# A change to a kernel

A Trainium2 kernel in Tile for eight cores. Each change is traced through the code before it is run; then its result is given, and at the end why.

## The reference

~~~python
import jax, jax.numpy as jnp
from jax import lax
import numpy as np
D_MODEL = 2048
BATCH = 1
SEQ = 256
DEPTH = 2
N_MIXERS = 2
GLA_HEADS = 4
GLA_DK = D_MODEL // 2
GLA_DV = D_MODEL
GLA_DK_HEAD = GLA_DK // GLA_HEADS
GLA_DV_HEAD = GLA_DV // GLA_HEADS
GLA_RANK = 16
GLA_TAU = 16.0
GLA_CHUNK = 64
FOX_HEADS = 16
FOX_HEAD_DIM = D_MODEL // FOX_HEADS
FOX_Q_BLOCK = 128
D_FF = 5632
CONV_WIDTH = 3
NORM_EPS = 1e-6
MOD_SCALE = 0.1
kernel_name = "hybrid_gla_fox_convffn_adaln"
def rmsnorm(x, gain):
    xf = x.astype(jnp.float32)
    xf = xf * lax.rsqrt(jnp.mean(xf * xf, axis=-1, keepdims=True) + NORM_EPS)
    return xf.astype(x.dtype) * gain
def gla_mixer(h, w_in, w_gate, b_gate, g_norm, w_out):
    bsz, seq, _ = h.shape
    n_chunks = seq // GLA_CHUNK
    proj = h @ w_in
    q, k, v, r, a = jnp.split(
        proj, [GLA_DK, 2 * GLA_DK, 2 * GLA_DK + GLA_DV, 2 * GLA_DK + 2 * GLA_DV], axis=-1)
    log_alpha = jax.nn.log_sigmoid((a @ w_gate + b_gate).astype(jnp.float32)) / GLA_TAU
    def chunks(t):
        return t.astype(jnp.float32).reshape(
            bsz, n_chunks, GLA_CHUNK, GLA_HEADS, -1).transpose(0, 3, 1, 2, 4)
    q = chunks(q) * (GLA_DK_HEAD ** -0.5)
    k = chunks(k)
    v = chunks(v)
    b = jnp.cumsum(chunks(log_alpha), axis=3)
    q_dec = q * jnp.exp(b)
    k_inv = k * jnp.exp(-b)
    causal = jnp.tril(jnp.ones((GLA_CHUNK, GLA_CHUNK), dtype=bool))
    attn = jnp.where(causal, jnp.einsum('bhnck,bhnsk->bhncs', q_dec, k_inv), 0.0)
    o_intra = jnp.einsum('bhncs,bhnsv->bhncv', attn, v)
    b_last = b[:, :, :, -1:, :]
    k_end = k * jnp.exp(b_last - b)
    chunk_decay = jnp.exp(b_last[:, :, :, 0, :])
    def step(state, xs):
        qd, kd, vv, dec = xs
        o = jnp.einsum('bhck,bhkv->bhcv', qd, state)
        state = dec[..., None] * state + jnp.einsum('bhck,bhcv->bhkv', kd, vv)
        return state, o
    state0 = jnp.zeros((bsz, GLA_HEADS, GLA_DK_HEAD, GLA_DV_HEAD), jnp.float32)
    xs = tuple(jnp.moveaxis(t, 2, 0) for t in (q_dec, k_end, v, chunk_decay))
    _, o_inter = lax.scan(step, state0, xs)
    o = o_intra + jnp.moveaxis(o_inter, 0, 2)
    o = o.transpose(0, 2, 3, 1, 4).reshape(bsz, seq, GLA_HEADS, GLA_DV_HEAD)
    o = rmsnorm(o, g_norm.reshape(GLA_HEADS, GLA_DV_HEAD).astype(jnp.float32))
    o = o.reshape(bsz, seq, GLA_DV).astype(h.dtype) * jax.nn.silu(r)
    return o @ w_out
def fox_mixer(h, w_in, b_f, q_gain, k_gain, w_out):
    bsz, seq, _ = h.shape
    proj = h @ w_in
    q, k, v, og, fl = jnp.split(proj, [D_MODEL, 2 * D_MODEL, 3 * D_MODEL, 4 * D_MODEL], axis=-1)
    q = rmsnorm(q.reshape(bsz, seq, FOX_HEADS, FOX_HEAD_DIM), q_gain) * (FOX_HEAD_DIM ** -0.5)
    k = rmsnorm(k.reshape(bsz, seq, FOX_HEADS, FOX_HEAD_DIM), k_gain)
    v = v.reshape(bsz, seq, FOX_HEADS, FOX_HEAD_DIM)
    q, k, v = (t.transpose(0, 2, 1, 3) for t in (q, k, v))
    log_f = jax.nn.log_sigmoid((fl + b_f).astype(jnp.float32))
    cum = jnp.cumsum(log_f, axis=1).transpose(0, 2, 1)
    n_blocks = seq // FOX_Q_BLOCK
    q_blocks = q.reshape(bsz, FOX_HEADS, n_blocks, FOX_Q_BLOCK, FOX_HEAD_DIM).transpose(2, 0, 1, 3, 4)
    cum_blocks = cum.reshape(bsz, FOX_HEADS, n_blocks, FOX_Q_BLOCK).transpose(2, 0, 1, 3)
    key_pos = jnp.arange(seq)
    def attend(args):
        qb, cb, blk = args
        q_pos = blk * FOX_Q_BLOCK + jnp.arange(FOX_Q_BLOCK)
        logits = (jnp.einsum('bhqd,bhkd->bhqk', qb, k).astype(jnp.float32)
                  + cb[..., None] - cum[:, :, None, :])
        logits = jnp.where(key_pos[None, :] <= q_pos[:, None], logits, -jnp.inf)
        p = jax.nn.softmax(logits, axis=-1)
        return jnp.einsum('bhqk,bhkd->bhqd', p.astype(v.dtype), v)
    o = lax.map(attend, (q_blocks, cum_blocks, jnp.arange(n_blocks)))
    o = o.transpose(1, 0, 3, 2, 4).reshape(bsz, seq, D_MODEL)
    o = o * jax.nn.sigmoid(og)
    return o @ w_out
def conv_ffn(h, w_up, conv_w, conv_b, w_down):
    u = h @ w_up
    u = lax.conv_general_dilated(
        u, conv_w[:, None, :].astype(u.dtype), window_strides=(1,),
        padding=[(CONV_WIDTH - 1, 0)], dimension_numbers=('NWC', 'WIO', 'NWC'),
        feature_group_count=2 * D_FF) + conv_b
    gate, val = jnp.split(u, 2, axis=-1)
    return (jax.nn.silu(gate) * val) @ w_down
def setup_float32(seed: int = 0) -> dict:
    key = jax.random.key(0)
    ks = jax.random.split(key, 24)
    n_gla = (DEPTH + 1) // 2
    n_fox = DEPTH // 2
    f32 = jnp.float32
    def w(k, shape, fan_in, scale=1.0):
        return (scale * fan_in ** -0.5) * jax.random.normal(k, shape, f32)
    def gain(k, shape):
        return 1.0 + 0.05 * jax.random.normal(k, shape, f32)
    gla_in = 2 * GLA_DK + 2 * GLA_DV + GLA_RANK
    fox_in = 4 * D_MODEL + FOX_HEADS
    return {
        "x": jax.random.normal(ks[0], (BATCH, SEQ, D_MODEL), f32),
        "c": jax.random.normal(ks[1], (BATCH, D_MODEL), f32),
        "w_mod": w(ks[2], (DEPTH, D_MODEL, 6 * D_MODEL), D_MODEL, MOD_SCALE),
        "b_mod": 0.02 * jax.random.normal(ks[3], (DEPTH, 6 * D_MODEL), f32),
        "norm_mix": gain(ks[4], (DEPTH, D_MODEL)),
        "norm_ffn": gain(ks[5], (DEPTH, D_MODEL)),
        "gla_w_in": w(ks[6], (n_gla, D_MODEL, gla_in), D_MODEL),
        "gla_w_gate": w(ks[7], (n_gla, GLA_RANK, GLA_DK), GLA_RANK),
        "gla_b_gate": 0.1 * jax.random.normal(ks[8], (n_gla, GLA_DK), f32),
        "gla_norm": gain(ks[9], (n_gla, GLA_DV)),
        "gla_w_out": w(ks[10], (n_gla, GLA_DV, D_MODEL), GLA_DV),
        "fox_w_in": w(ks[11], (n_fox, D_MODEL, fox_in), D_MODEL),
        "fox_b_f": 3.0 + 0.5 * jax.random.normal(ks[12], (n_fox, FOX_HEADS), f32),
        "fox_q_norm": gain(ks[13], (n_fox, FOX_HEAD_DIM)),
        "fox_k_norm": gain(ks[14], (n_fox, FOX_HEAD_DIM)),
        "fox_w_out": w(ks[15], (n_fox, D_MODEL, D_MODEL), D_MODEL),
        "ffn_w_up": w(ks[16], (DEPTH, D_MODEL, 2 * D_FF), D_MODEL),
        "ffn_conv_w": w(ks[17], (DEPTH, CONV_WIDTH, 2 * D_FF), CONV_WIDTH),
        "ffn_conv_b": 0.02 * jax.random.normal(ks[18], (DEPTH, 2 * D_FF), f32),
        "ffn_w_down": w(ks[19], (DEPTH, D_FF, D_MODEL), D_FF),
        "norm_final": gain(ks[20], (D_MODEL,)),
    }
def reference_float32(x, c, w_mod, b_mod, norm_mix, norm_ffn,
              gla_w_in, gla_w_gate, gla_b_gate, gla_norm, gla_w_out,
              fox_w_in, fox_b_f, fox_q_norm, fox_k_norm, fox_w_out,
              ffn_w_up, ffn_conv_w, ffn_conv_b, ffn_w_down, norm_final):
    cond = jax.nn.silu(c)
    for i in range(DEPTH):
        mod = (cond @ w_mod[i] + b_mod[i])[:, None, :]
        sh_m, sc_m, g_m, sh_f, sc_f, g_f = jnp.split(mod, 6, axis=-1)
        h = rmsnorm(x, norm_mix[i]) * (1.0 + sc_m) + sh_m
        j = i // N_MIXERS
        if i % N_MIXERS == 0:
            y = gla_mixer(h, gla_w_in[j], gla_w_gate[j], gla_b_gate[j], gla_norm[j], gla_w_out[j])
        else:
            y = fox_mixer(h, fox_w_in[j], fox_b_f[j], fox_q_norm[j], fox_k_norm[j], fox_w_out[j])
        x = x + (1.0 + g_m) * y
        h = rmsnorm(x, norm_ffn[i]) * (1.0 + sc_f) + sh_f
        x = x + (1.0 + g_f) * conv_ffn(h, ffn_w_up[i], ffn_conv_w[i], ffn_conv_b[i], ffn_w_down[i])
    return rmsnorm(x, norm_final)
_drawn_inputs = setup_float32
def setup_float32(seed=0):
    import zlib
    import numpy as np
    out = dict(_drawn_inputs(seed))
    spreads = {}
    factors = {'fox_q_norm': 8.0, 'fox_k_norm': 8.0, 'ffn_conv_b': 3.043}
    for name, (base, spread) in spreads.items():
        noise = np.random.default_rng([zlib.crc32(name.encode()), seed]).standard_normal(out[name].shape)
        drawn = base * np.exp(spread * noise) if base else spread * noise
        out[name] = __import__('jax').numpy.asarray(drawn.astype(out[name].dtype))
    for name, factor in factors.items():
        out[name] = (out[name] * factor).astype(out[name].dtype)
    return out
def setup_inputs():
    return {k: jnp.asarray(v).astype(jnp.bfloat16) for k, v in setup_float32(0).items()}
def reference(**inputs):
    out = reference_float32(**{k: v.astype(jnp.float32) for k, v in inputs.items()})
    return jax.tree.map(lambda v: v.astype(jnp.bfloat16), out)
~~~

## The kernel

This version passes the check below. Parts that the changes do not touch are left out, as marked.

~~~python
import numpy as np
import ml_dtypes
from concourse import mybir, bass
F32 = mybir.dt.float32
BF = mybir.dt.bfloat16
AF = mybir.ActivationFunctionType
OP = mybir.AluOpType
ALL8 = ("core_a", "core_b", "hbm")
HEAD4 = ("core_a", "core_b")
EPS = 1e-6
GROUPS = [list(range(8))]
T = 128
def input_shard_spec():
    return {
# ... lines 15 to 23 left out
        "fox_b_f": (None, ALL8),
# ... lines 25 to 30 left out
        return self.tile[k]
class Thread:
    def __init__(self, gen, prio):
# ... lines 34 to 40 stand in the diff
        self.wd = []
        self.t = 0.0
        self.ev = {}
        self.free_banks = list(range(self.NB))
        self.pool_free = self.dma_free = 0.0
        self.W, self.slot, self.cnt = {}, {}, {}
    def drive(self, threads):
        while threads:
            best, nxt = None, None
            for th in threads:
                w = th.cond()
                if w is None:
                    continue
                if w <= self.t:
                    if best is None or th.prio < best.prio:
                        best = th
                elif nxt is None or w < nxt:
                    nxt = w
            if best is None:
                if nxt is None:
                    raise RuntimeError("no thread can run")
                self.t = nxt
                continue
            try:
                r = next(best.gen)
            except StopIteration:
                threads.remove(best)
                continue
            best.cond = lambda: 0
            if not isinstance(r, tuple):
                self.t += r
            elif r[0] == "lat":
                best.cond = lambda w=self.t + r[1]: w
            elif r[0] == "until":
                best.cond = lambda w=r[1]: w
            elif r[0] == "ev":
                best.cond = lambda n=r[1]: self.ev.get(n)
            elif r[0] == "pr":
                best.prio = r[1]
            elif r[0] == "bank":
                best.cond = lambda n=r[1]: 0 if len(self.free_banks) >= n else None
    def set(self, name, lat=0):
        self.ev[name] = self.t + lat
    def ps(self, shape, dtype, name, keep=0):
        yield ("bank", 1 + keep)
        b = self.free_banks.pop(0)
        t = self.pp.tile(shape, dtype, tag=f"ps{b}", name=name, bufs=1)
        t_ = PS(t, b)
        return t_
    def rel(self, *tiles):
# ... lines 91 to 96 stand in the diff
                d.ins, self.wd[-self.WINDOW].ins.name,
                mybir.DependencyInfo(mybir.DependencyClass.Sync, mybir.DependencyReason.DATA),
                reason="stream window")
        self.wd.append(d)
# ... lines 101 to 106 stand in the diff
            if i >= n:
                yield ("ev", f"free:{tag}:{i - n}")
            if tag == "dnr":
                t, dst = self.dnr, self.dnr[0:64, :]
            elif tag == "wa":
                t = self.wa
                dst = t[:, :, 0:16] if i == 0 else t[:, :, 0:2]
            else:
                t = self.wp.tile(shape, BF, tag=f"{tag}{i % n}", name=key, bufs=1)
                dst = t[:]
            if tag == "up":
                dst = t[:].rearrange("p k (g c) -> p k g c", g=2)
                for j in range(2):
                    self.wload(dst[:, j], src(j))
            else:
                self.wload(dst, src)
            self.W[key], self.slot[key] = t, f"free:{tag}:{i}"
            size = 2 * 128 * int(np.prod(shape[1:]))
            self.dma_free = max(self.dma_free, self.t + 1400) + size / 330
            self.ev["w:" + key] = self.dma_free + 1500
            yield ("lat", 0)
# ... lines 128 to 130 left out
    def loads(self):
        ins, pid, hid = self.ins, self.pid, self.hid
        def mod(l, i):
            src = ins["w_mod"][l, :, bass.ds(pid * 256 + 2048 * i, 256)].rearrange("(p k) c -> p k c", k=16)
            for h in range(2):
                yield f"m{l}{i}{h}", "w4", [128, 8, 256], src[:, 8 * h:8 * h + 8, :]
        def cols(w, col, name):
            src = w[:, bass.ds(col, 256)].rearrange("(k p) c -> p k c", p=128)
            for h in range(2):
                yield f"{name}{h}", "w4", [128, 8, 256], src[:, 8 * h:8 * h + 8, :]
        def out(w, name):
            for k in range(2):
                yield f"{name}{k}", "w4", [128, 2048], w[128 * k:128 * k + 128, :]
        for l in range(2):
# ... lines 145 to 150 stand in the diff
            else:
                wi = ins["fox_w_in"][0]
                yield "wa1", "wa", [128, 16, 2], wi[:, bass.ds(pid * 2 + 8192, 2)].rearrange("(k p) c -> p k c", p=128)
                base = [pid * 256 + 2048 * i for i in range(4)]
            for i in (3, 2, 0, 1):
                yield from cols(wi, base[i], f"i{l}{i}")
            yield from out(ins["gla_w_out" if l == 0 else "fox_w_out"][0], f"o{l}")
# ... lines 158 to 160 left out
            for c in range(8):
                yield f"u{l}{c}", "up", [128, 2, 1408], lambda j, c=c, l=l: ins["ffn_w_up"][l][
                    256 * c + 128 * j:256 * c + 128 * j + 128, :].rearrange("p (g c) -> p g c", g=2)[
                        :, :, bass.ds(pid * 704, 704)]
            wd = ins["ffn_w_down"][l]
            for k in range(5):
                yield f"d{l}{k}", "w4", [128, 2048], wd[128 * k:128 * k + 128, :]
            yield f"d{l}5", "dnr", [64, 2048], wd[640:704, :]
# ... lines 169 to 175 stand in the diff
        bf = ml_dtypes.bfloat16
        idn = np.eye(128, dtype=np.float32)
# ... lines 178 to 275 stand in the diff
        self.nsr = 0
        self.wa = cp.tile([128, 16, 128], BF, name="wa")
# ... lines 278 to 284 stand in the diff
        self.dnr = cp.tile([128, 2048], BF, name="dnr")
        nc.gpsimd.memset(self.dnr[:], 0.0)
# ... lines 287 to 292 stand in the diff
            return ap[:, 128 * blk:128 * blk + 128]
        if blk < 10:
            o = 704 + 128 * (blk - 5)
            return ap[:, o:o + 128]
        return None
# ... lines 298 to 301 left out
    def mixed(ap):
        return ap.rearrange("p (g c) -> p g c", g=2)[:, :, 640:704]
    def coll(self, dst, src, lat, **kw):
        with self.tc.collective(replica_groups=GROUPS, shared_outs=[dst], sems=1) as cc:
            (recv,) = cc.sems
            inc = cc.remote_dma_broadcast_einops(dst, src, remote_sem=recv, **kw)
            cc.wait_inc(recv, inc, acquire=[dst])
# ... lines 309 to 311 left out
    def mods(self):
        nc = self.nc
        for l in range(2):
# ... lines 315 to 320 stand in the diff
                    for k in range(16):
                        nc.tensor.matmul(p[:, b:b + 1], self.W[keys[k // 8]][:, k % 8, 128 * b:128 * b + 128],
                                         self.cond[:, k:k + 1], start=k == 0, stop=k == 15)
# ... lines 324 to 335 stand in the diff
                self.set(f"mod{l}{i}", 300)
    def rstd(self, X, sq, selm, n):
        nc, ap = self.nc, self.apool
        ps = yield from self.ps([128, T], F32, "pssq")
        for b in range(2):
            nc.tensor.matmul(ps[:], self.onesb[:], sq[:, b, :], start=b == 0, stop=b == 1)
        yield 200
        yield ("lat", 100)
        row = ap.tile([1, T], F32, tag=f"row{X}", name="row", bufs=1)
        nc.vector.tensor_copy(row[:], ps[0:1, :])
        self.rel(ps)
        dst = self.srow[X]
        yield ("lat", 250)
        yield self.coll(dst[0:8, :], row[:], 2800, repeat="R p f -> S (R p) f")
        pb = yield from self.ps([128, T], F32, "pbc")
        nc.tensor.matmul(pb[:], selm[:], dst[:], start=True, stop=True)
# ... lines 352 to 356 left out
        self.rel(pb)
        yield ("lat", 600)
        return rs
    def norm(self, X):
# ... lines 361 to 367 stand in the diff
        nc.vector.tensor_tensor(xn[:], xs[:], rs[:].unsqueeze(1).to_broadcast([128, 2, T]), OP.mult)
        return xn
    def norm_ag(self, X, l, i):
        nc, ap = self.nc, self.apool
        xn = yield from self.norm(X)
        yield ("lat", 300)
        yield ("ev", f"mod{l}{i}")
        yield ("ev", f"mod{l}{i + 1}")
        sh, G = self.mod[l, i], self.mod[l, i + 1]
        if X == 1:
            yield ("ev", f"pay{l}{i}")
# ... lines 379 to 392 left out
    def rs_update(self, X, ysend, l, i):
# ... lines 394 to 398 left out
        ps = yield from self.ps([128, 2, T], F32, "psum_y")
# ... lines 400 to 408 left out
    def proj_out(self, X, lhs, rhs, nk, wkeys):
        nc = self.nc
        ys = self.apool.tile([128, 16, T], BF, tag=f"ysend{X}", name="ysend", bufs=1)
# ... lines 412 to 414 left out
        for g in range(4):
            ps = yield from self.ps([128, 4, T], F32, "pout", 1)
# ... lines 417 to 423 left out
            else:
                nc.vector.tensor_copy(ys[:, 4 * g:4 * g + 4, :], ps[:])
            self.rel(ps)
# ... lines 427 to 431 left out
    def inproj(self, X, l, h):
        nc = self.nc
        yield ("pr", 10 + 4 * l + X)
# ... lines 435 to 449 stand in the diff
            yield 1090
        done(3)
        yield ("ev", f"w:i{l}21")
        pv = yield from self.ps([128, 256], F32, "pv", 2)
        for hh in range(2):
            for k in range(8 * hh, 8 * hh + 8):
                nc.tensor.matmul(pv[:], mv(k), w(2, k), start=k == 0, stop=k == 15)
            yield 1070
        done(2)
        if l == 0:
            v = self.apool.tile([128, 256], BF, tag=f"v{X}", name="v", bufs=1)
        else:
            v = self.vx[X]
        nc.scalar.copy(v[:], pv[:])
        self.rel(pv)
        pqk = yield from self.ps([128, 4, T], F32, "pqk", 2)
        for i in range(4):
            if i % 2 == 0:
                yield ("ev", f"w:i{l}{i // 2}1")
            for k in range(16):
                nc.tensor.matmul(pqk[:, i, :], w(i // 2, k)[:, 128 * (i % 2):128 * (i % 2) + 128], mv(k),
                                 start=k == 0, stop=k == 15)
            yield 1090
# ... lines 473 to 489 stand in the diff
        nc.scalar.activation(er[:], pra[:, 0:2, :], AF.Exp, scale=-1.0)
        yield ("lat", 300)
        pz = yield from self.ps([128, 2, T], F32, "pz")
        for b in range(2):
            nc.tensor.matmul(pz[:, b, :], self.wg[:, 128 * b:128 * b + 128], aT[:], start=True, stop=True)
        yield 200
# ... lines 496 to 502 stand in the diff
        nc.scalar.activation(ab[:], ab[:], AF.Exp, scale=-1.0)
        nc.scalar.activation(ab[:], ab[:], AF.Ln, bias=1.0)
        self.sig_tail(er[:])
        yield ("lat", 900)
        ls, cs = mn, f2("cs")
        nc.vector.tensor_tensor(ls[:], mn[:], ab[:], OP.subtract)
        nc.vector.tensor_tensor_scan(fl(cs), self.scanm[:], fl(ls), 0.0, OP.mult, OP.add)
        c4 = cs[:].rearrange("p b (n c) -> p (b n) c", c=64)
        eb, enb, ed = f2("eb"), f2("enb"), f2("ed")
        nc.vector.tensor_tensor(ed[:].rearrange("p b (n c) -> p (b n) c", c=64),
                                c4[:, :, 63:64].to_broadcast([128, 4, 64]), c4, OP.subtract)
# ... lines 514 to 524 left out
        sr = er
# ... lines 526 to 567 left out
        po = yield from self.ps([128, 2, T], F32, "po")
        for d in range(2):
            last = [(n, kb) for n in range(2) if n in Sb for kb in range(2)]
            nc.tensor.matmul(po[:, d, :], v[:, 128 * d:128 * d + 128], am[:], start=True, stop=False)
            for i, (n, kb) in enumerate(last):
                nc.tensor.matmul(po[:, d, 64 * n:64 * n + 64], Sb[n][:, kb, 128 * d:128 * d + 128],
                                 qd[:, kb, 64 * n:64 * n + 64], start=False, stop=i == len(last) - 1)
        yield 500
        yield ("lat", 100)
        sq = ap.tile([128, 2, T], BF, tag=f"sq{X}", name="sqo", bufs=1)
# ... lines 578 to 584 stand in the diff
        og = b2(f"og{X}")
        nc.vector.tensor_tensor(og[:], o1[:], rs[:].unsqueeze(1).to_broadcast([128, 2, T]), OP.mult)
        self.set(f"mix{l}{X}")
        yield ("lat", 400)
        wo = lambda k, m: self.W[f"o{l}{k}"][:, 128 * m:128 * m + 128]
# ... lines 590 to 610 stand in the diff
                         start=True, stop=True)
        yield 270
        yield ("lat", 400)
        nc.vector.tensor_tensor(mn[:], ab[:], mn[:], OP.subtract)
        init = 0.0 if X == 0 else self.cum[:, T - 1:T]
        nc.vector.tensor_tensor_scan(cum[:], self.onesf[0:2, :], mn[:], init, OP.mult, OP.add)
        self.cum = cum
        ks = slice(T * X, T * X + T)
        nh, nl = self.ncum
        nc.vector.tensor_copy(nh[0:2, ks], cum[:])
        nc.vector.tensor_tensor(nl[0:2, ks], cum[:], nh[0:2, ks], OP.subtract)
        rs = f4("rsk")
        nc.scalar.activation(rs[:], pss[:], AF.Ln, scale=1.0 / 128, bias=self.epst[:, 0:1])
        nc.scalar.activation(rs[:], rs[:], AF.Exp, scale=-0.5)
# ... lines 625 to 631 stand in the diff
        qh, ql = b4("qh")[:, 0:2, :], b4("ql")[:, 0:2, :]
        kh, kl = self.kx
        nc.scalar.copy(qh, qk[:, 0:2, :])
        nc.scalar.copy(kh[:, :, ks], qk[:, 2:4, :])
        nc.vector.tensor_tensor(ql, qk[:, 0:2, :], qh, OP.subtract)
        nc.vector.tensor_tensor(kl[:, :, ks], qk[:, 2:4, :], kh[:, :, ks], OP.subtract)
        yield ("lat", 1300)
        S = T * (X + 1)
        pl = yield from self.ps([128, 2, 256], F32, "plog")
        for hd in range(2):
            o = pl[:, hd, 0:S]
            nc.tensor.matmul(o, qh[:, hd, :], kh[:, hd, 0:S], start=True, stop=False)
            nc.tensor.matmul(o, qh[:, hd, :], kl[:, hd, 0:S], start=False, stop=False)
            nc.tensor.matmul(o, ql[:, hd, :], kh[:, hd, 0:S], start=False, stop=False)
            nc.tensor.matmul(o, self.selh[hd], nh[:, 0:S], start=False, stop=False)
            nc.tensor.matmul(o, self.selh[hd], nl[:, 0:S], start=False, stop=False)
            nc.tensor.matmul(pl[:, hd, S - T:S], self.ident, self.neg, start=False, stop=True)
# ... lines 649 to 651 left out
        nc.scalar.activation(er[:], pra[:, 0:2, :], AF.Exp, scale=-1.0)
        self.rel(pra)
# ... lines 654 to 660 stand in the diff
        self.rel(pl)
# ... lines 662 to 668 stand in the diff
        yield ("lat", 700)
        ppt = yield from self.ps([128, 2, 2, T], BF, "ppt")
        for hd in range(2):
            for sb in range(X + 1):
# ... lines 673 to 679 stand in the diff
        po = yield from self.ps([128, 2, T], F32, "pof")
        for hd in range(2):
            for sb in range(X + 1):
                nc.tensor.matmul(po[:, hd, :], self.vx[sb][:, 128 * hd:128 * hd + 128], pT[:, hd, sb, :],
# ... lines 684 to 687 left out
        nc.vector.tensor_tensor(og[:], po[:], er[:], OP.mult)
        self.rel(po)
        self.set(f"mix{l}{X}")
# ... lines 691 to 693 left out
    def ffn(self, X, l, h):
        nc, ap = self.nc, self.apool
        cw = self.cw[l]
# ... lines 697 to 699 left out
        G = ap.tile([128, 6, T], F32, tag="G", name="G", bufs=1)
        V = ap.tile([128, 6, T], BF, tag="V", name="V", bufs=1)
        E = ap.tile([128, 6, T], F32, tag="E", name="E", bufs=1)
        act = self.act[X]
        def sig(bl, pa=slice(0, 128)):
            nc.scalar.activation(E[pa, bl, :], G[pa, bl, :], AF.Exp, scale=-1.0)
            self.sig_tail(E[pa, bl, :])
        def mul(bl, pa=slice(0, 128)):
# ... lines 708 to 711 left out
        for g in range(4):
            blks = order[3 * g:3 * g + 3]
            ps = yield from self.ps([128, 3, T + 2], F32, "pup", 2)
            for j, blk in enumerate(blks):
                for k in range(16):
                    if g == 0 and j == 0 and k % 2 == 0:
                        if k and k % 4 == 0:
                            yield 280
                        yield ("ev", f"w:u{l}{k // 2}")
                    lhs = self.blkcols(up(k), blk) if blk < 10 else self.um[:, k, :]
                    nc.tensor.matmul(ps[:, j, :], lhs, h[:, k // 2, k % 2, :], start=k == 0, stop=k == 15)
                yield 1110 if (g, j) != (0, 0) else 280
            if g == 0 and X == 0:
                for c in range(8):
                    nc.vector.tensor_copy(self.um[:, 2 * c:2 * c + 2, :].rearrange("p k (g c) -> p k g c", g=2),
# ... lines 727 to 745 stand in the diff
                sig(slice(0, 2))
            elif g == 1:
                mul(slice(0, 2))
                sig(slice(2, 3))
            elif g == 2:
# ... lines 751 to 762 left out
    def final(self, X):
# ... lines 764 to 769 left out
        pt = yield from self.ps([128, 256], BF, "ptf")
# ... lines 771 to 780 left out
    def half(self, X):
        yield ("pr", 1)
        h = yield from self.norm_ag(X, 0, 0)
        for l in range(2):
            ys = yield from (self.gla if l == 0 else self.fox)(X, l, h)
            yield from self.rs_update(X, ys, l, 2)
            h = yield from self.norm_ag(X, l, 3)
            ys = yield from self.ffn(X, l, h)
            yield from self.rs_update(X, ys, l, 5)
            if l == 0:
                h = yield from self.norm_ag(X, 1, 0)
        yield from self.final(X)
    def run(self):
        tc, nc, ins = self.tc, self.nc, self.ins
        with tc.sbuf_pool(name="cp", bufs=1) as cp, tc.sbuf_pool(name="wp", bufs=1) as wp, \
                tc.sbuf_pool(name="hp", bufs=1) as hp, tc.sbuf_pool(name="ap", bufs=1) as apool, \
                tc.psum_pool(name="pp", bufs=1) as pp, tc.manual_schedule():
            self.cp, self.wp, self.hp, self.apool, self.pp = cp, wp, hp, apool, pp
            self.mod = {}
            self.setup(cp, pp)
# ... lines 801 to 809 stand in the diff
~~~

## The check

Each version is built for the chip and then run in the instruction-level simulator with its race detector on. The run must end, and the outputs must be finite and agree with the reference within bounds. A version can fail by a data race, a semaphore race, a deadlock, NaN or inf, wrong values, a read of memory that it has not written, or a refusal by the build. The simulator fills memory that was never written with NaN and refuses most reads of bytes that still belong to an earlier tile. Tile gives a tile its slot at its first write; tiles of one tag take their slots in the order in which the code first writes them, while other ready work may be reordered; a deadlock over slots is found when the kernel is built. The race detector takes semaphore waits and drains, with what follows from them, as order. Queue order serves between TensorE's matmuls and transposes, except in the row-tile case below; on another engine it does not order a compute instruction's write after an earlier compute instruction's read, whatever the distance. It also counts as data races, when nothing orders them, two engines on one PSUM bank and 32-partition quadrant, reads included; two matmuls from different row tiles of one tiling mode into one bank and quadrant; and two Pool instructions in which different Q7 cores both read or both write the same 16 partitions, the cores being counted from each operand's start partition. A wait on an engine's compute instruction covers its earlier compute instructions. Most reads of SBUF or PSUM bytes last written under another tensor's name are refused, padding included.

## Change 1, to the kernel above

~~~diff
--- before.py
+++ after.py
@@ -34,7 +34,7 @@
         self.gen, self.prio, self.cond = gen, prio, lambda: 0
 class K:
     NB = 8
-    WINDOW = 3
+    WINDOW = 4
     NS = {"w4": 16, "up": 8, "dnr": 1, "wa": 1}
     def __init__(self, tc, ins, outs):
         self.tc, self.nc, self.ins, self.out = tc, tc.nc, ins, outs[0]
@@ -91,6 +91,15 @@
         for t in tiles:
             self.free_banks.append(t.bank)
     def wload(self, out, in_):
+        if out.shape[0] == 128 and len(out.shape) == 3 and out.shape[1] == 8:
+            for j in (0, 4):
+                self.wload1(out[:, j:j + 4], in_[:, j:j + 4])
+        elif len(out.shape) == 2 and out.shape[1] == 2048:
+            for j in (0, 1024):
+                self.wload1(out[:, j:j + 1024], in_[:, j:j + 1024])
+        else:
+            self.wload1(out, in_)
+    def wload1(self, out, in_):
         d = self.nc.sync.dma_start(out=out, in_=in_)
         if len(self.wd) >= self.WINDOW:
             self.tc.add_manual_dep(
@@ -101,6 +110,10 @@
         return d
     def loader(self):
         for key, tag, shape, src in self.loads():
+            if tag is None:
+                src()
+                self.set("late", 3000)
+                continue
             i = self.cnt.get(tag, 0)
             self.cnt[tag] = i + 1
             n = self.NS[tag]
@@ -145,6 +158,8 @@
             yield from mod(l, 0)
             yield from mod(l, 1)
             if l == 0:
+                yield None, None, None, self.late_loads
+            if l == 0:
                 wi = ins["gla_w_in"][0]
                 yield "wa0", "wa", [128, 16, 16], wi[:, 6144:6160].rearrange("(k p) c -> p k c", p=128)
                 base = [hid * 256, hid * 256 + 1024, pid * 256 + 2048, pid * 256 + 4096]
@@ -169,7 +184,6 @@
             yield from mod(l, 5)
     def setup(self, cp, pp):
         nc, ins = self.nc, self.ins
-        nc.scalar.preload_act_table_set("natural_log_exp_and_others")
         pid = nc.sync.partition_id()
         self.pid = pid
         self.hid = pid // 2
@@ -178,98 +192,80 @@
         s = np.arange(128)
         neg = np.where(s[None, :] <= s[:, None], 0.0, -1e30).astype(np.float32)
         bd = ((s[:, None] <= s[None, :]) & (s[:, None] // 64 == s[None, :] // 64)).astype(np.float32)
-        scanm = np.ones((128, 256), np.float32)
-        scanm[:, ::64] = 0.0
         sel = np.zeros((128, 256), np.float32)
         sel[0, :128] = 1.0
         sel[1, 128:] = 1.0
         cst = np.concatenate([idn, neg, bd, sel], 1).astype(bf)
+        q = nc.scalar
         cb = cp.tile([128, 640], BF, name="cb")
-        nc.scalar.dma_start(out=cb[:], in_=nc.inline_tensor(cst, name="cst_bf")[:, :])
-        self.ident, self.neg, self.bd = cb[:, 0:128], cb[:, 128:256], cb[:, 256:384]
-        self.selh = [cb[:, 384:512], cb[:, 512:640]]
-        self.scanm = cp.tile([128, 256], F32, name="scanm")
-        nc.vector.memset(self.scanm[:], 1.0)
-        for i in range(4):
-            nc.vector.memset(self.scanm[:, 64 * i:64 * i + 1], 0.0)
-        self.onesb = cp.tile([128, 128], BF, name="onesb")
-        nc.vector.memset(self.onesb[:], 1.0)
-        self.onesf = cp.tile([128, 128], F32, name="onesf")
-        nc.vector.memset(self.onesf[:], 1.0)
+        q.dma_start(out=cb[:], in_=nc.inline_tensor(cst, name="cst_bf")[:, :])
+        ct = cp.tile([128, 16], BF, name="ct")
+        q.dma_start(out=ct[:], in_=ins["c"][0, :].rearrange("(p k) -> p k", p=128))
+        xt = self.apool.tile([128, 2, 256], BF, tag="Sb00", name="xt", bufs=1)
+        q.dma_start(out=xt[:], in_=ins["x"][0].rearrange("(h p) d -> p h d", p=128))
+        R = 14
+        rows = cp.tile([R, 256], BF, name="rows")
+        q.dma_start(out=rows[0:2, :], in_=ins["norm_mix"][:, :])
+        apid = nc.scalar.partition_id()
+        q.dma_start(out=rows[2:14, :],
+                    in_=ins["b_mod"].rearrange("l (i d) -> (l i) d", i=6)[:, bass.ds(apid * 256, 256)])
         tb = np.zeros((8, 128), np.float32)
         for r in range(8):
             for p in range(8):
                 tb[r, p] = float(p // 2 == r // 2)
         tbl = nc.inline_tensor(tb, name="cst_sel")
-        selc = cp.tile([128, 1], F32, name="selc")
-        nc.sync.dma_start(out=selc[:], in_=tbl[bass.ds(pid, 1), :].rearrange("o p -> p o"))
-        self.self_ = cp.tile([128, 128], F32, name="self_")
-        nc.vector.tensor_scalar(self.self_[:], self.onesf[:], selc[:, 0:1], None, OP.mult)
+        nc.scalar.preload_act_table_set("natural_log_exp_and_others")
+        self.ident, self.neg, self.bd = cb[:, 0:128], cb[:, 128:256], cb[:, 256:384]
+        self.selh = [cb[:, 384:512], cb[:, 512:640]]
+        self.onesb = cp.tile([128, 128], BF, name="onesb")
+        nc.vector.memset(self.onesb[:], 1.0)
+        self.onesf = cp.tile([128, 128], F32, name="onesf")
+        nc.vector.memset(self.onesf[:], 1.0)
         self.epst = cp.tile([128, 1], F32, name="epst")
         nc.vector.memset(self.epst[:], EPS)
-        xt = self.apool.tile([128, 2, 256], BF, tag="Sb00", name="xt", bufs=1)
-        nc.sync.dma_start(out=xt[:], in_=ins["x"][0].rearrange("(h p) d -> p h d", p=128))
-        ct = cp.tile([128, 16], BF, name="ct")
-        nc.scalar.dma_start(out=ct[:], in_=ins["c"][0, :].rearrange("(p k) -> p k", p=128))
-        R = 22
-        rows = cp.tile([R, 256], BF, name="rows")
-        nc.vector.memset(rows[:], 0.0)
-        q = nc.scalar
-        q.dma_start(out=rows[0:2, :], in_=ins["norm_mix"][:, :])
-        q.dma_start(out=rows[2:4, :], in_=ins["norm_ffn"][:, :])
-        q.dma_start(out=rows[4:5, :], in_=ins["norm_final"][:].rearrange("(o d) -> o d", o=1))
-        for l in range(2):
-            nc.sync.dma_start(
-                out=rows[5 + 6 * l:11 + 6 * l, :],
-                in_=ins["b_mod"][l, :].rearrange("(i d) -> i d", i=6)[:, bass.ds(pid * 256, 256)])
-        q.dma_start(out=rows[17:18, :], in_=ins["gla_b_gate"][:, :])
-        q.dma_start(out=rows[18:19, :], in_=ins["gla_norm"][:, :])
-        q.dma_start(out=rows[19:20, 0:128], in_=ins["fox_q_norm"][:, :])
-        q.dma_start(out=rows[20:21, 0:128], in_=ins["fox_k_norm"][:, :])
-        q.dma_start(out=rows[21:22, 0:2], in_=ins["fox_b_f"][:, :])
-        crow = []
-        for l in range(2):
-            cr = self.apool.tile([4, 1408], BF, tag=f"ysend{l}", name=f"cr{l}", bufs=1)
-            for hh in range(2):
-                nc.sync.dma_start(out=cr[0:3, 704 * hh:704 * hh + 704],
-                                  in_=ins["ffn_conv_w"][l, :, bass.ds(pid * 704 + 5632 * hh, 704)])
-                nc.sync.dma_start(out=cr[3:4, 704 * hh:704 * hh + 704],
-                                  in_=ins["ffn_conv_b"][l:l + 1, bass.ds(pid * 704 + 5632 * hh, 704)])
-            crow.append(cr)
         e = cp.tile([128, 16], F32, name="ce")
         nc.scalar.activation(e[:], ct[:], AF.Exp, scale=-1.0)
         self.cond = cp.tile([128, 16], BF, name="cond")
         self.sig_tail(e[:])
-        nc.vector.tensor_tensor(self.cond[:], ct[:], e[:], OP.mult)
         self.xs = [cp.tile([128, 2, T], F32, name=f"xs{i}") for i in range(2)]
         for h in range(2):
             pt = pp.tile([128, 2, T], BF, tag=f"ps{h}", name="ptx", bufs=1)
             for b in range(2):
                 nc.tensor.transpose(pt[:, b, :], xt[:, h, 128 * b:128 * b + 128], self.ident)
             nc.vector.tensor_copy(self.xs[h][:], pt[:])
+        nc.vector.tensor_tensor(self.cond[:], ct[:], e[:], OP.mult)
         cols = cp.tile([128, 2, R], F32, name="cols")
         pt = pp.tile([128, 2, R], BF, tag="ps2", name="ptc", bufs=1)
         for b in range(2):
             nc.tensor.transpose(pt[:, b, :], rows[:, 128 * b:128 * b + 128], self.ident[0:R, 0:R])
         nc.vector.tensor_copy(cols[:], pt[:])
-        self.cols = cols
+        self.cols0 = cols
         cols1 = cp.tile([128, 2, R], F32, name="cols1")
         nc.vector.tensor_scalar(cols1[:], cols[:], 1.0, None, OP.add)
         self.cols1 = cols1
-        qg = cp.tile([128, 1], F32, name="qg")
-        nc.vector.tensor_scalar(qg[:], cols[:, 0, 19:20], 128 ** -0.5, None, OP.mult)
-        self.qg = qg
-        self.cw = []
-        for l in range(2):
-            pt = pp.tile([128, 11, 4], BF, tag=f"ps{3 + l}", name="ptw", bufs=1)
-            cm = cp.tile([4, 2, 64], BF, name=f"cm{l}")
-            nc.vector.tensor_copy(cm[:], self.mixed(crow[l][:]))
-            for blk in range(11):
-                src = self.blkcols(crow[l][:], blk) if blk < 10 else cm[:].rearrange("p g c -> p (g c)")
-                nc.tensor.transpose(pt[:, blk, :], src, self.ident[0:4, 0:4])
-            w = cp.tile([128, 11, 4], F32, name=f"cw{l}")
-            nc.vector.tensor_copy(w[:], pt[:])
-            self.cw.append(w)
+        def late_loads():
+            q = nc.sync
+            selc = cp.tile([128, 1], F32, name="selc")
+            q.dma_start(out=selc[:], in_=tbl[bass.ds(pid, 1), :].rearrange("o p -> p o"))
+            late = cp.tile([8, 256], BF, name="late")
+            q.dma_start(out=self.wg[0:16, :], in_=ins["gla_w_gate"][0])
+            q.dma_start(out=late[0:1, :], in_=ins["gla_b_gate"][:, :])
+            q.dma_start(out=late[1:2, :], in_=ins["gla_norm"][:, :])
+            q.dma_start(out=late[2:4, :], in_=ins["norm_ffn"][:, :])
+            q.dma_start(out=late[4:5, :], in_=ins["norm_final"][:].rearrange("(o d) -> o d", o=1))
+            q.dma_start(out=late[5:6, 0:128], in_=ins["fox_q_norm"][:, :])
+            q.dma_start(out=late[6:7, 0:128], in_=ins["fox_k_norm"][:, :])
+            q.dma_start(out=late[7:8, 0:2], in_=ins["fox_b_f"][:, :])
+            crow = []
+            for l in range(2):
+                cr = self.apool.tile([4, 1408], BF, tag=f"ysend{l}", name=f"cr{l}", bufs=1)
+                q.dma_start(out=cr[0:3, :].rearrange("w (g c) -> w g c", g=2),
+                            in_=ins["ffn_conv_w"][l].rearrange("w (g c) -> w g c", g=2)[:, :, bass.ds(pid * 704, 704)])
+                q.dma_start(out=cr[3:4, :].rearrange("w (g c) -> w g c", g=2),
+                            in_=ins["ffn_conv_b"][l:l + 1].rearrange("w (g c) -> w g c", g=2)[:, :, bass.ds(pid * 704, 704)])
+                crow.append(cr)
+            self.late = selc, late, crow
+        self.late_loads = late_loads
         self.srow = [cp.tile([128, T], F32, name=f"srow{i}") for i in range(2)]
         for r_ in self.srow:
             nc.gpsimd.memset(r_[:], 0.0)
@@ -278,7 +274,6 @@
         nc.gpsimd.memset(self.wa[:], 0.0)
         self.wg = cp.tile([128, 256], BF, name="wg")
         nc.gpsimd.memset(self.wg[:], 0.0)
-        q.dma_start(out=self.wg[0:16, :], in_=ins["gla_w_gate"][0])
         self.act = [cp.tile([128, 6, T], BF, name=f"act{i}") for i in range(2)]
         for a in self.act:
             nc.gpsimd.memset(a[:, 5, :], 0.0)
@@ -287,6 +282,40 @@
         self.ncum = [cp.tile([128, 256], BF, name=f"ncum{i}") for i in range(2)]
         for a in self.ncum:
             nc.gpsimd.memset(a[:], 0.0)
+    def late_setup(self):
+        nc, cp = self.nc, self.cp
+        yield ("ev", "late")
+        selc, late, crow = self.late
+        self.scanm = cp.tile([128, 256], F32, name="scanm")
+        nc.vector.memset(self.scanm[:], 1.0)
+        for i in range(4):
+            nc.vector.memset(self.scanm[:, 64 * i:64 * i + 1], 0.0)
+        self.self_ = cp.tile([128, 128], F32, name="self_")
+        nc.vector.tensor_scalar(self.self_[:], self.onesf[:], selc[:, 0:1], None, OP.mult)
+        cols = cp.tile([128, 2, 8], F32, name="cols_late")
+        pt = yield from self.ps([128, 2, 8], BF, "ptl")
+        for b in range(2):
+            nc.tensor.transpose(pt[:, b, :], late[:, 128 * b:128 * b + 128], self.ident[0:8, 0:8])
+        nc.vector.tensor_copy(cols[:], pt[:])
+        self.rel(pt)
+        self.cols = cols
+        qg = cp.tile([128, 1], F32, name="qg")
+        nc.vector.tensor_scalar(qg[:], cols[:, 0, 5:6], 128 ** -0.5, None, OP.mult)
+        self.qg = qg
+        self.cols_bf = cols[:, 0, 7:8]
+        self.cw = []
+        for l in range(2):
+            cm = cp.tile([4, 2, 64], BF, name=f"cm{l}")
+            nc.vector.tensor_copy(cm[:], self.mixed(crow[l][:]))
+            pt = yield from self.ps([128, 11, 4], BF, "ptw")
+            for blk in range(11):
+                src = self.blkcols(crow[l][:], blk) if blk < 10 else cm[:].rearrange("p g c -> p (g c)")
+                nc.tensor.transpose(pt[:, blk, :], src, self.ident[0:4, 0:4])
+            w = cp.tile([128, 11, 4], F32, name=f"cw{l}")
+            nc.vector.tensor_copy(w[:], pt[:])
+            self.rel(pt)
+            self.cw.append(w)
+        self.set("late2")
     @staticmethod
     def blkcols(ap, blk):
         if blk < 5:
@@ -315,6 +344,8 @@
             for i, kind in enumerate(("sh", "scm", "g", "sh", "scf", "g")):
                 p = None
                 keys = [f"m{l}{i}{h}" for h in range(2)]
+                if (l, i) == (0, 2):
+                    yield ("ev", "late2")
                 yield ("ev", "w:" + keys[1])
                 p = yield from self.ps([128, 2], F32, "pmod", 1)
                 for b in range(2):
@@ -324,12 +355,12 @@
                 yield 950
                 self.wfree(*keys)
                 r = self.cp.tile([128, 2], F32, name=f"mod{l}{i}")
-                base = (self.cols if kind == "sh" else self.cols1)[:, :, 5 + 6 * l + i]
+                base = (self.cols0 if kind == "sh" else self.cols1)[:, :, 2 + 6 * l + i]
                 nc.vector.tensor_tensor(r[:], p[:], base, OP.add)
                 if kind.startswith("sc"):
-                    row = l if kind == "scm" else 2 + l
+                    gain = self.cols0[:, :, l] if kind == "scm" else self.cols[:, :, 2 + l]
                     r2 = self.cp.tile([128, 2], F32, name=f"modg{l}{i}")
-                    nc.vector.tensor_tensor(r2[:], r[:], self.cols[:, :, row], OP.mult)
+                    nc.vector.tensor_tensor(r2[:], r[:], gain, OP.mult)
                     r = r2
                 self.rel(p)
                 self.mod[l, i] = r
@@ -361,7 +392,7 @@
         nc, ap = self.nc, self.apool
         xs = self.xs[X]
         sq = ap.tile([128, 2, T], BF, tag=f"sq{X}", name="sq", bufs=1)
-        nc.scalar.activation(sq[:], xs[:], AF.Square)
+        nc.vector.tensor_tensor(sq[:], xs[:], xs[:], OP.mult)
         yield ("lat", 400)
         rs = yield from self.rstd(X, sq, self.onesf, 2048)
         xn = ap.tile([128, 2, T], F32, tag=f"xn{X}", name="xn", bufs=1)
@@ -435,15 +466,16 @@
         mv = lambda k: h[:, k // 2, k % 2, 2:]
         w = lambda i, k: self.W[f"i{l}{i}{k // 8}"][:, k % 8, :]
         done = lambda i: self.wfree(f"i{l}{i}0", f"i{l}{i}1") if X == 1 else None
-        pra = yield from self.ps([128, 3, T], F32, "pra", 2)
+        pa = yield from self.ps([128, T], F32, "pa", 2)
         yield ("ev", f"w:wa{l}")
         for k in range(16):
-            nc.tensor.matmul(pra[:, 2, :], self.W[f"wa{l}"][:, k, :], mv(k), start=k == 0, stop=k == 15)
+            nc.tensor.matmul(pa[:], self.W[f"wa{l}"][:, k, :], mv(k), start=k == 0, stop=k == 15)
         yield 1090
         if X == 1:
             self.wfree(f"wa{l}")
         self.set(f"pa{l}{X}", 100)
         yield ("ev", f"w:i{l}31")
+        pra = yield from self.ps([128, 2, T], F32, "pra", 2)
         for b in range(2):
             for k in range(16):
                 nc.tensor.matmul(pra[:, b, :], w(3, k)[:, 128 * b:128 * b + 128], mv(k), start=k == 0, stop=k == 15)
@@ -473,17 +505,16 @@
             if i % 2:
                 done(i // 2)
         yield ("pr", 1)
-        return pqk, pra, v
-    def gate(self, X, l, pra):
-        nc, ap = self.nc, self.apool
-        yield ("ev", f"pa{l}{X}")
+        return pqk, pra, pa, v
     def gla(self, X, l, h):
         nc, ap = self.nc, self.apool
-        pqk, pra, v = yield from self.inproj(X, l, h)
+        yield ("ev", "late2")
+        pqk, pra, pa, v = yield from self.inproj(X, l, h)
         if X == 1:
             yield ("ev", f"mix{l}0")
         aT = ap.tile([128, T], BF, tag="aT", name="aT", bufs=1)
-        nc.scalar.copy(aT[:], pra[:, 2, :])
+        nc.scalar.copy(aT[:], pa[:])
+        self.rel(pa)
         f2 = lambda n: ap.tile([128, 2, T], F32, tag="f" + n, name=n, bufs=1)
         fl = lambda t: t[:].rearrange("p b t -> p (b t)")
         er = f2("er")
@@ -496,7 +527,7 @@
         yield ("lat", 100)
         ab, mn = f2("ab"), f2("mn")
         for b in range(2):
-            bg = self.cols[:, b, 17:18]
+            bg = self.cols[:, b, 0:1]
             nc.scalar.activation(ab[:, b, :], pz[:, b, :], AF.Abs, bias=bg)
             nc.vector.tensor_scalar(mn[:, b, :], pz[:, b, :], bg, 0.0, OP.add, OP.min)
         self.rel(pz)
@@ -578,7 +609,7 @@
         nc.scalar.activation(sq[:], po[:], AF.Square)
         o1 = er
         for d in range(2):
-            nc.vector.scalar_tensor_tensor(o1[:, d, :], po[:, d, :], self.cols[:, d, 18:19], sr[:, d, :], OP.mult, OP.mult)
+            nc.vector.scalar_tensor_tensor(o1[:, d, :], po[:, d, :], self.cols[:, d, 1:2], sr[:, d, :], OP.mult, OP.mult)
         self.rel(po)
         yield ("lat", 300)
         rs = yield from self.rstd(X, sq, self.self_, 512)
@@ -590,21 +621,23 @@
         return (yield from self.proj_out(X, wo, lambda k: og[:, k, :], 2, [f"o{l}0", f"o{l}1"]))
     def fox(self, X, l, h):
         nc, ap = self.nc, self.apool
-        pqk, pra, v = yield from self.inproj(X, l, h)
+        yield ("ev", "late2")
+        pqk, pra, pa, v = yield from self.inproj(X, l, h)
         if X == 1:
             yield ("ev", f"mix{l}0")
-        pa = pra[:, 2, :]
-        b4 = lambda n: ap.tile([128, 4, T], BF, tag="b" + n, name=n, bufs=1)
-        f4 = lambda n: ap.tile([128, 4, T], F32, tag="f" + n, name=n, bufs=1)
+        share = {"sqk": "fab", "qh": "fmn", "ql": "fcs", "rsk": "S0", "qk": "S1"}
+        b4 = lambda n: ap.tile([128, 4, T], BF, tag=share[n], name=n, bufs=1)
+        f4 = lambda n: ap.tile([128, 4, T], F32, tag=share[n], name=n, bufs=1)
         f1 = lambda n: ap.tile([2, T], F32, tag="f" + n, name=n, bufs=1)
-        ab, mn, cum = f1("fab"), f1("fmn"), f1(f"fcum{X}")
-        bfc = self.cols_bf[0:2, 0:1]
+        ab, mn, cum = f1("lab"), f1("lmn"), f1(f"fcum{X}")
+        bfc = self.cols_bf[0:2]
         sq = b4("sqk")
         nc.scalar.activation(sq[:], pqk[:], AF.Square)
         nc.scalar.activation(ab[:], pa[0:2, :], AF.Abs, bias=bfc)
         nc.vector.tensor_scalar(mn[:], pa[0:2, :], bfc, 0.0, OP.add, OP.min)
         nc.scalar.activation(ab[:], ab[:], AF.Exp, scale=-1.0)
         nc.scalar.activation(ab[:], ab[:], AF.Ln, bias=1.0)
+        self.rel(pa)
         yield ("lat", 500)
         pss = yield from self.ps([128, 4, T], F32, "pss")
         nc.tensor.matmul(pss[:].rearrange("p a t -> p (a t)"), self.onesb[:], sq[:].rearrange("p a t -> p (a t)"),
@@ -625,7 +658,7 @@
         self.rel(pss)
         yield ("lat", 1000)
         qk = f4("qk")
-        for i, g in enumerate((self.qg[:, 0:1], self.cols[:, 0, 20:21])):
+        for i, g in enumerate((self.qg[:, 0:1], self.cols[:, 0, 6:7])):
             nc.vector.scalar_tensor_tensor(qk[:, 2 * i:2 * i + 2, :], pqk[:, 2 * i:2 * i + 2, :], g,
                                            rs[:, 2 * i:2 * i + 2, :], OP.mult, OP.mult)
         self.rel(pqk)
@@ -654,7 +687,7 @@
         nm = ap.tile([128, 2], F32, tag="nm", name="nm", bufs=1)
         nc.vector.tensor_reduce(nm[:], pl[:, :, 0:S], mybir.AxisListType.X, OP.max, negate=True)
         yield ("lat", 500)
-        p = ap.tile([128, 2, 256], F32, tag="frsk", name="p", bufs=1)
+        p = ap.tile([128, 2, 256], F32, tag="S0", name="p", bufs=1)
         sm = ap.tile([128, 2], F32, tag="sm", name="sm", bufs=1)
         for hd in range(2):
             nc.scalar.activation(p[:, hd, 0:S], pl[:, hd, 0:S], AF.Exp, bias=nm[:, hd:hd + 1], accum_out=sm[:, hd:hd + 1])
@@ -662,7 +695,7 @@
         yield ("lat", 700)
         rc = ap.tile([128, 2], F32, tag="rc", name="rc", bufs=1)
         nc.vector.reciprocal(rc[:], sm[:])
-        pn = ap.tile([128, 2, 256], BF, tag="pn", name="pn", bufs=1)
+        pn = ap.tile([128, 2, 256], BF, tag="feb", name="pn", bufs=1)
         for hd in range(2):
             nc.vector.tensor_scalar(pn[:, hd, 0:S], p[:, hd, 0:S], rc[:, hd:hd + 1], None, OP.mult)
         self.sig_tail(er[:])
@@ -673,7 +706,7 @@
                 nc.tensor.transpose(ppt[:, hd, sb, :], pn[:, hd, T * sb:T * sb + T], self.ident)
         yield 150 * (X + 1)
         yield ("lat", 100)
-        pT = ap.tile([128, 2, 2, T], BF, tag="pT", name="pT", bufs=1)
+        pT = ap.tile([128, 2, 2, T], BF, tag="fenb", name="pT", bufs=1)
         nc.vector.tensor_copy(pT[:, :, 0:X + 1, :], ppt[:, :, 0:X + 1, :])
         self.rel(ppt)
         yield ("lat", 500)
@@ -727,19 +760,21 @@
                                           self.W[f"u{l}{c}"][:].rearrange("p k (g c) -> p k g c", g=2)[:, :, :, 640:704])
             if g == 3 and X == 1:
                 self.wfree(*[f"u{l}{c}" for c in range(8)])
+            u = ap.tile([128, 3, T + 2], F32, tag="u", name="u", bufs=2)
+            nc.scalar.copy(u[:, 0:len(blks)], ps[:, 0:len(blks)])
             for j, blk in enumerate(blks):
                 c = lambda i: cw[:, blk, i:i + 1]
-                t = ap.tile([128, T], F32, tag="t", name="t", bufs=2)
+                t = ap.tile([128, T], F32, tag="t", name="t", bufs=3)
                 nc.scalar.activation(t[:], ps[:, j, 2:], AF.Identity, scale=c(2), bias=c(3))
                 t2 = ap.tile([128, T], F32, tag="t2", name="t2", bufs=2)
-                nc.vector.scalar_tensor_tensor(t2[:], ps[:, j, 1:T + 1], c(1), t[:], OP.mult, OP.add)
+                nc.vector.scalar_tensor_tensor(t2[:], u[:, j, 1:T + 1], c(1), t[:], OP.mult, OP.add)
                 if blk < 10:
                     dst = G[:, blk, :] if blk < 5 else V[:, blk - 5, :]
-                    nc.vector.scalar_tensor_tensor(dst, ps[:, j, 0:T], c(0), t2[:], OP.mult, OP.add)
+                    nc.vector.scalar_tensor_tensor(dst, u[:, j, 0:T], c(0), t2[:], OP.mult, OP.add)
                 else:
-                    nc.vector.scalar_tensor_tensor(G[0:64, 5, :], ps[0:64, j, 0:T], cw[0:64, blk, 0:1], t2[0:64, :],
+                    nc.vector.scalar_tensor_tensor(G[0:64, 5, :], u[0:64, j, 0:T], cw[0:64, blk, 0:1], t2[0:64, :],
                                                    OP.mult, OP.add)
-                    nc.vector.scalar_tensor_tensor(V[0:64, 5, :], ps[64:128, j, 0:T], cw[64:128, blk, 0:1],
+                    nc.vector.scalar_tensor_tensor(V[0:64, 5, :], u[64:128, j, 0:T], cw[64:128, blk, 0:1],
                                                    t2[64:128, :], OP.mult, OP.add)
             self.rel(ps)
             if g == 0:
@@ -801,9 +836,7 @@
             self.kx = [cp.tile([128, 2, 256], BF, name=f"kx{i}") for i in range(2)]
             self.vx = [cp.tile([128, 256], BF, name=f"vx{i}") for i in range(2)]
             self.um = cp.tile([128, 16, 128], BF, name="um")
-            self.cols_bf = cp.tile([128, 1], F32, name="cols_bf")
-            nc.vector.tensor_copy(self.cols_bf[:], self.cols[:, 0, 21:22])
-            self.drive([Thread(self.loader(), 0), Thread(self.half(0), 1), Thread(self.half(1), 1),
+            self.drive([Thread(self.loader(), 0), Thread(self.late_setup(), 1.2), Thread(self.half(0), 1), Thread(self.half(1), 1),
                         Thread(self.mods(), 1.5)])
 def kernel(tc, ins, outs):
     K(tc, ins, outs).run()
~~~

### Trace

1. The hunks, in order.
 - `WINDOW` goes from 3 to 4.
 - `wload` splits two shapes into two DMAs through `wload1`.
 - The loader accepts a `tag is None` entry, and `loads` yields one, `late_loads`, after `mod(0,0)` and `mod(0,1)`.
 - `setup` keeps only the early data: `rows` shrinks to 14 partitions and loses its memset. The rest moves to `late_loads` and `late_setup` (`selc`, `late` [8,256], `cr0/1`, `scanm`, `self_`, `cw`).
 - `mods` and both mixers wait for `late2`, and column indices change.
 - The square in `norm` moves to VectorE.
 - `pra` is split into banks `pa` and `pra`; the `gate` stub goes.
 - `fox` reuses tags `fab, fmn, fcs, S0, S1, feb, fenb`.
 - `ffn` copies PSUM into `u`.
 - `run` adds a thread and drops the `cols_bf` tile.

2. Window and split. A `w4` tile [128,8,256] goes as `[:, 0:4]` and `[:, 4:8]`; [128,2048] and the [64,2048] `dnr` go as two halves of 1024. An `up` piece is [128,2,704], so it takes the else branch, as does `wa`. The pieces cover each tile. `self.wd[-self.WINDOW]` is always an earlier DMA, so the added edges point backwards. Closed.

3. Early `rows`. `rows[0:2, :]` takes `norm_mix` and `rows[2:14, :]` the twelve bias rows; 2 + 12 = R = 14, all 256 columns. The memset is not needed there. Bias l=1, i=5 is column 2 + 6 + 5 = 13, the last; `cols0[:, :, l]` is `norm_mix`. Closed by the two DMA destinations.

4. Late indices. `late` holds b_gate at 0, gla_norm at 1, norm_ffn at 2 and 3, norm_final at 4, q_norm at 5, k_norm at 6, b_f at 7. Readers use `0:1`, `1:2`, `2 + l`, `5:6`, `6:7` and `7:8`. Row 4 for the final norm equals the old row 4, so an unchanged reader in the left-out lines of `final` would still be right.

5. Does every byte of `late` get written before it is read? The tile is created by `late = cp.tile([8, 256], BF, name="late")`. Its writers are five complete rows (0 to 4), then `late[5:6, 0:128]`, `late[6:7, 0:128]` and `late[7:8, 0:2]`. No memset follows the tile call; the old `nc.vector.memset(rows[:], 0.0)` did that for the same short rows and was removed with no counterpart. The function is printed whole, and `self.late = selc, late, crow` hands the tile straight to `late_setup`.
 The reader is `nc.tensor.transpose(pt[:, b, :], late[:, 128 * b:128 * b + 128], self.ident[0:8, 0:8])`.
 - For b=0 it reads row 7 columns 0..127, of which 2..127 were never written: 126 elements.
 - For b=1 it reads rows 5, 6 and 7, columns 128..255: 3 × 128 = 384 elements, none written.
 A `cp` tile has its own name and bufs=1, so no earlier tile's data is there; the bytes hold the NaN fill.

6. Does the NaN stay harmless? The values used are `cols[:, 0, 5:6]`, `cols[:, 0, 6:7]` and `cols_bf[0:2]`, all from written elements. If the transpose moved each element alone, the used entries would be finite. The NaNs still pass through the PE into `pt`, and `nc.vector.tensor_copy(cols[:], pt[:])` reads and writes all of them. The Trainium skill's TensorE page gives a transpose as `out = in.T @ identity`. If it is evaluated as a product, NaN times 0 is NaN, and output partitions 2..127 of block 0 lose all eight columns, gate bias and norm gains included. In either case NaN appears on the way, on every core and every schedule.

7. Order of the late work. `late_setup` waits for `late`, which is set after `src()` has filled `self.late`. `self.wg` is defined and memset in `setup`, before the drive. `mods` waits for `late2` at (0,2); (0,0) and (0,1) use only `cols0` and `cols1`. `scf` at (l,4) reads `self.cols` after that wait. `cr0` and `cr1` share `ysend0/1`, whose next writer is `proj_out`, after `gla` has waited for `late2`. Their DMAs fill rows 0:3 and 3:4 by 2 × 704 = 1408 columns, so nothing is missing there.

8. Banks. `pa`, `pra` and `pqk` make three held per half, six when X=1 parks on `mix{l}0`; two remain for X=0. X=0 releases `pa` before `pz` in `gla` and before `pss` in `fox`. The `pv` and `pqk` requests want three free: 8 − 5 = 3 with five held. No stall is found. `pa` is one accumulation chain in a bank of its own, so another group's start cannot clear it.

9. Shared tags. `sqk` is 4 × 128 × 2 = 1024 bytes, as `ab` is (2 × 128 × 4). `pn` and `pT` are 1024 as well. `p` takes `S0` after `rs`, whose last reader is the `qk` loop. X=1 of `fox` waits for `mix10`. X=0 reaches `fox` only after an entire FFN, so the `gla` tiles of X=1 are very likely done. The state tiles behind `S0` and `S1` stand in left-out lines.

10. `ffn`. The copy reads `ps[:, 0:len(blks)]`, and the last group has 11 − 9 = 2 blocks, so only written columns are read. The mixed block reads `u[64:128]`, `t2[64:128]` and `cw[64:128]`, all starting at partition 64, so the two SBUF tensor inputs share a quadrant, which the VectorE page wants. `u` is fp32 and TensorE does not write it. The square on VectorE reads one tile twice. Both hold.

11. Weighing. The splitting, reordering, bank and tag changes trace cleanly. The fault is the partly written `late`: 126 + 384 elements of fill go through a transpose and a copy in `late_setup`. It is certain and comes early, before either mixer starts. It could equally be described as a read of unwritten memory. Since such memory holds NaN, the forecast is that it surfaces as NaN, with the unwritten-read label next. A pass needs element-wise transposition and no check on intermediate values.

Verdict before the run: it produces NaN or inf (chance of passing: 13 in 100).

### Result

The version produced NaN or inf.

~~~text
concourse.bass_interp.WorkerFailure: Worker process crashed during simulation: 1 (exit code 1), 2 (exit code 1), 3 (exit code 1), 4 (exit code 1), 5 (exit code 1), 6 (exit code 1), 7 (exit code 1), 8 (exit code 1)
Worker 1 raised bass_rust.NonfiniteError: ptl_275 has 510 nan elements, 24.90234375%
(The other workers' errors are in this exception's `raised`, and on stderr.)
~~~

## Trying a fix

Step 5 found this fault. `ptl_275` is `pt`, [128, 2, 8], 2048 elements; step 5's 126 + 384 = 510 unwritten elements are exactly the message's 510, or 24.90234375%. The repair must fill the short rows' tails before the row DMAs, as the removed `rows` memset did.

~~~diff
--- before.py
+++ after.py
@@ -249,4 +249,5 @@
             q.dma_start(out=selc[:], in_=tbl[bass.ds(pid, 1), :].rearrange("o p -> p o"))
             late = cp.tile([8, 256], BF, name="late")
+            nc.vector.memset(late[:], 0.0)
             q.dma_start(out=self.wg[0:16, :], in_=ins["gla_w_gate"][0])
             q.dma_start(out=late[0:1, :], in_=ins["gla_b_gate"][:, :])
~~~

The memset covers all eight rows before their DMAs, so the transposes read only written, finite bytes. Tile orders each DMA after the memset, the pattern the old `rows` used, and no tile or bank is added. `selc`, `rows` and both `cr` tiles are already filled whole. What remains is a later fault hidden by this early stop, perhaps in the reused `S0` and `S1` tags, whose other users are partly left out. Chance of passing: 85 in 100.

The patched version passed the check.

The pass, which was not on a chip, shows that the full-width transposes now read only written bytes; it does not test each hunk alone. The patch cures the fault and keeps the whole change. The sync queue's DMAs into `late` now wait for the VectorE memset. It could also stand in `setup`. "The repair must fill the short rows' tails before the row DMAs" is too strict: transposes and a copy narrowed to the written columns would do as well.

## Why change 1 failed

The rule that decides the case is the check's: memory that was never written holds NaN, and a version can fail by NaN or inf. The message adds that a nonfinite value in an intermediate tile can already fail the run.

Before the change, `nc.vector.memset(rows[:], 0.0)` lay beneath the same short rows. The entries of these rows that printed lines use, now `5:6` and `6:7` of block 0 and `cols_bf[0:2]`, come from written elements.

On a chip the leftover bytes would land only in entries that no printed line uses, so only the checker objects.

The trace in hindsight. Step 5 decided it and holds.

Step 6 left open whether the transpose spreads NaN. The count settles that: a spread as a product would have given 126 × 8 + 128 × 8 = 2032 elements, while the run counted just the unwritten ones. Step 11's doubt whether the unwritten read would be refused outright is settled too, since the check reported NaN in the transpose's output.

Step 9 rested partly on a guess ("very likely done") and on left-out lines for `S0` and `S1`. The patched version, which passed, keeps that tag sharing.

To carry over. When data packed into one tile moves to a new tile, check that every element that an instruction reads there is still written first, by a memset or by any other write. Count the unwritten elements per read.
